# A change to a kernel

A Trainium2 kernel in raw Bass. Each change is traced through the code before it is run; then its result is given, and at the end why.

## The inputs

From the reference program:

~~~python
D_MODEL = 1024
BATCH = 1
SEQ = 512
DEPTH = 1
DEC_BATCH = 1
DEC_SEQ = 64
PAST_LEN = 128
CHUNK = 64
D_CONV = 1024
CONV_A_WIDTH = 3
N_HEADS = 8
HEAD_K = 128
HEAD_V = 128
QK_DIM = N_HEADS * HEAD_K
V_DIM = N_HEADS * HEAD_V
QKV_DIM = 2 * QK_DIM + V_DIM
CONV_QKV_WIDTH = 4
IN_DIM = 3 * D_CONV + QKV_DIM + V_DIM + 2 * N_HEADS + 2 * D_MODEL
N_GROUPS = 4
EXPERTS_PER_GROUP = 8
N_EXPERTS = N_GROUPS * EXPERTS_PER_GROUP
TOP_K = 2
D_EXPERT = 256
EPS = 1e-6
kernel_name = "hybrid_conv_gdn_hmoe_stream_step"
~~~

The reference program's inputs, by name, type and shape:

~~~text
x_prompt: float32 [1, 512, 1024]
x_sample: float32 [1, 64, 1024]
cache_conv_a: float32 [1, 1, 2, 1024]
cache_conv_qkv: float32 [1, 1, 3, 3072]
state_gdn: float32 [1, 1, 8, 128, 128]
norm1_g: float32 [1, 1024]
w_in: float32 [1, 1024, 9232]
conv_a_w: float32 [1, 3, 1024]
w_out_a: float32 [1, 1024, 1024]
conv_qkv_w: float32 [1, 4, 3072]
a_log: float32 [1, 8]
dt_bias: float32 [1, 8]
onorm_g: float32 [1, 128]
w_out_b: float32 [1, 1024, 1024]
w_o: float32 [1, 1024, 1024]
norm2_g: float32 [1, 1024]
w_router_group: float32 [1, 1024, 4]
b_router_group: float32 [1, 4]
w_router_expert: float32 [1, 1024, 32]
b_router_expert: float32 [1, 32]
w_gate: float32 [1, 32, 1024, 256]
w_up: float32 [1, 32, 1024, 256]
w_down: float32 [1, 32, 256, 1024]
final_g: float32 [1024]
~~~

## The kernel

This version passes the check below. Parts that the changes do not touch are left out, as marked.

~~~python
from contextlib import ExitStack
import numpy as np
import concourse.bass as bass
from concourse import mybir
F32 = mybir.dt.float32
F32R = mybir.dt.float32r
I32 = mybir.dt.int32
ALU = mybir.AluOpType
ACT = mybir.ActivationFunctionType
X = mybir.AxisListType.X
P = 128
D = 1024
KC = D // P
# ... lines 14 to 16 left out
UNITS = 5
# ... lines 18 to 55 left out
def encoder_layer(nc, A, O):
# ... lines 57 to 62 left out
    with top:
        def sem(name):
            return top.enter_context(nc.semaphore(name))
# ... lines 66 to 79 left out
        before = const[:, C_BEFORE:C_BEFORE + P]
# ... lines 81 to 88 left out
        small_sb = sb(top, "stats", [P, 64])
        epsq = small_sb[:, 60:62]
# ... lines 91 to 179 left out
        x2 = sb(a2, "x2", [P, UNITS, D])
# ... lines 181 to 197 left out
        g2row = sb(p3, "g2row", [P, D])
# ... lines 199 to 221 left out
        tn = sb(p3, "tn", [P, UNITS, D])
# ... lines 223 to 236 left out
        xb = [sb(p4, f"xb{k}", [P, D]) for k in range(2)]
# ... lines 238 to 259 left out
        x_square, x_root, x_recip, x_scaled = (sem(f"x_{s}") for s in ("square", "root", "recip", "scaled"))
# ... lines 261 to 381 left out
        def gdn_scalar(act, p, g):
# ... lines 383 to 396 left out
            if step == 2 and k == LAST - 1:
                act.wait_ge(s["t_turned"], n)
                w = level_units(k) * P
                act.activation(TT[:, 0:w], wideB[:, 0:w], ACT.Copy).then_inc(s["tt_set"], 1)
            c, step = chunk_at(p)
            if step == 1:
                act.wait_ge(s["tx_done"], 4 * g + c + 1)
                for j, u in enumerate(chunk_units(c)):
                    ins = act.activation(vr[:, U[u]], wideB[:, 512 + j * P:512 + (j + 1) * P], ACT.Copy,
                                         scale=st[:, ST_BRK + u:ST_BRK + u + 1])
# ... lines 407 to 562 left out
        def split_high(act, i, t):
            act.wait_ge(w_in[t % 3], 16 * (3 * i + t // 3 + 1))
            wait(act, proj_done, 2 * TILES * i + 2 * (t - 2))
            act.activation(whi[t % 3][:, :, :], wraw[t % 3][:, :, :], ACT.Copy).then_inc(w_high, 1)
# ... lines 567 to 573 left out
        def proj_scalar(act, p, i, last=False):
# ... lines 575 to 580 left out
            if part == PER - 1 and t < TC:
                act.wait_ge(proj_done, 2 * TILES * i + h + 1)
                src = proj[h % 3]
                if t in (TQ, TK, TV):
                    wait(act, conv_step, 12 * (i - 1) + 4 * (t - TQ) + 4)
                    wait(act, tail_kept, 2 * (i - 1) + 1)
                    for lo, count, first, stream in PIECES[hh]:
                        c = padded(first, stream, 3)
                        ins = act.activation(raw[:, t - TQ, c:c + count], src[:, lo:lo + count], ACT.Copy)
# ... lines 590 to 592 left out
                elif t in (TGA, TGB):
                    wait(act, gate_out, 32 * i)
                    ins = act.activation(gate[t - TGA][:, hh * HALF:(hh + 1) * HALF], src[:, 0:HALF], ACT.Tanh,
                                         scale=0.5)
                else:
                    wait(act, tail_kept, 2 * i)
                    wait(act, a_step, 3 * i)
                    for lo, count, first, stream in PIECES[hh]:
                        c = padded(first, stream, 2)
                        ins = act.activation(ubuf[:, c:c + count], src[:, lo:lo + count], ACT.Copy)
# ... lines 603 to 693 left out
        xT_added, o_back, x2_set, oT_zero = (sem("o_" + k) for k in ("added", "back", "x2", "zero"))
        sq_set, ss_set, wrg_set = (sem(k) for k in ("sq_set", "ss_set", "wrg_set"))
        n_names = "logits out scaled".split()
        nx = {k: sem("n_" + k) for k in n_names}
        p3_in, route, route_act, route_pe, zero_set, zero_out = (sem(k) for k in
                                                                 ("p3_in", "route", "route_act", "route_pe", "zero_set", "zero_out"))
# ... lines 700 to 713 left out
        def root_table(act, column):
            act.activation(small_sb[:, column:column + 1], epsq[:, 1:2], ACT.Sqrt)
# ... lines 716 to 721 left out
        def x_turned_tensor(pe, c):
            pe.wait_ge(x_scaled, c + 1)
# ... lines 724 to 752 left out
        def decays_scalar(act, part):
# ... lines 754 to 759 left out
            act.activation(row[:, 0, :], basb[:, :, 0:HEADS], ACT.Tanh, scale=0.5).then_inc(dec_act, 1)
            act.wait_ge(dec_dve, 3)
            act.activation(row[:, 3, :], row[:, 2, :], ACT.Exp, scale=-1.0).then_inc(dec_act, 1)
# ... lines 763 to 815 left out
        def rows_scalar(act):
            act.wait_ge(s["rows_turned"], 1)
            act.activation(rowt[:, :], small[0:2 * HEADS * UNITS, 128:256], ACT.Copy).then_inc(s["rows_kept"], 1)
# ... lines 819 to 843 left out
        def fill_scalar(act, p):
# ... lines 845 to 847 left out
            if p < YA_PARTS:
                j = 2 * p
                act.activation(xnh[:, j:j + 2, 0:TOK], ya[:, j:j + 2, :], ACT.Copy).then_inc(ya_high, 1)
# ... lines 851 to 853 left out
            if p in YB_AT:
# ... lines 855 to 857 left out
                act.activation(ybh[:, j, :], yb[:, j, :], ACT.Copy).then_inc(yb_high, 1)
# ... lines 859 to 901 left out
        def back_tensor(pe, q, k):
            n = q - 2 * KC
            pe.wait_ge(xT_added, n + 1)
            wait(pe, x2_set, n)
# ... lines 906 to 913 left out
            mm.then_inc(nx["logits"], 1)
# ... lines 915 to 926 left out
        def out_split_high(act, q, k):
# ... lines 928 to 935 left out
            act.activation(whi[w][:, :, :], wraw[w][:, :, :], ACT.Copy).then_inc(p2_high, 1)
# ... lines 937 to 941 left out
        def mix_high(act, q, k):
            m = q - KC
            act.wait_ge(m_sum, m + 1)
            act.activation(mh[:, at(m), :].rearrange("p a m -> p (a m)"), mix[k][:, :], ACT.Copy, scale=0.5)\
               .then_inc(m_high, 1)
        def x2_evict(act, q, k):
# ... lines 948 to 951 left out
            act.activation(x2[:, :, n * P:(n + 1) * P], wideA[:, 0:UW].rearrange("p (u m) -> p u m", m=P),
                           ACT.Copy).then_inc(x2_set, 1)
        def phase2_scalar(act):
            act.wait_ge(s["yb_set"], HEADS)
            act.activation(ybh[:, HEADS - 1, :], yb[:, HEADS - 1, :], ACT.Copy).then_inc(yb_high, 1)
# ... lines 957 to 974 left out
                if q == 3 * KC - 4:
                    weights_high(act, 0, 0, PART_A)
                if q == 3 * KC - 3:
                    weights_high(act, 0, 0, PART_B)
        def mix_a(dve, q):
            dve.wait_ge(g_in[q % 2], 16 * (q // 2 + 1))
            dve.wait_ge(y_done, 2 * q + 2)
            for hh in range(2):
                h = slice(hh * HALF, (hh + 1) * HALF)
                ins = dve.scalar_tensor_tensor(ya[:, q, h], gate[q % 2][:, h], 1.0, proj[(2 * q + hh) % 3][:, 0:HALF],
                                               ALU.add, ALU.mult)
            ins.then_inc(mixed, 1)
        def mix_b(dve, q, k):
            m = q - KC
            if isinstance(q, int):
                dve.wait_ge(g_in[k], 16 * (q // 2 + 1))
            else:
                dve.wait_ge(g_in[k], 8 * (q - k) + 16)
            dve.wait_ge(y_done, 2 * q + 2)
            for hh in range(2):
                h = slice(hh * HALF, (hh + 1) * HALF)
                ins = dve.scalar_tensor_tensor(mix[k][:, h], tg[k][:, h], 1.0, banks[k][hh][:, 0:HALF],
                                               ALU.add, ALU.mult)
            ins.then_inc(mixed, 1)
            dve.wait_ge(mixed, q + 1)
            dve.tensor_tensor(mix[k][:, :], mix[k][:, :], ya[:, at(m), :].rearrange("p a m -> p (a m)"), ALU.add)\
               .then_inc(m_sum, 1)
            dve.wait_ge(m_high, m + 1)
            dve.scalar_tensor_tensor(ml[:, at(m), :].rearrange("p a m -> p (a m)"), mix[k][:, :], 0.5,
                                     mh[:, at(m), :].bitcast(F32).rearrange("p a m -> p (a m)"),
                                     ALU.mult, ALU.subtract).then_inc(m_low, 1)
        def xT_add(dve, q, k):
            n = q - 2 * KC
            dve.wait_ge(g_in[k], 16 * (q // 2 + 1))
            dve.wait_ge(y_done, 2 * q + 2)
            wait(dve, nx["logits"], n - 1)
            for hh in range(2):
                h = slice(hh * HALF, (hh + 1) * HALF)
                ins = dve.tensor_tensor(oT[k][:, h], banks[k][hh][:, 0:HALF], xT[k][:, h], ALU.add)
            ins.then_inc(xT_added, 1)
        def ss_part(dve, q, k):
            n = q - 2 * KC
            dve.wait_ge(sq_set, n + 1)
            dve.tensor_reduce(ss[:, n, :], sqn[k][:, :].rearrange("p (u m) -> p u m", m=P), X, ALU.add)\
               .then_inc(ss_set, 1)
        def phase2_vector(dve):
            yb_low_part(dve, HEADS - 1)
            out_split_low(dve, KC + 1, 1)
            mix_b(dve, KC, 0)
            with dve.Fori(KC // 2 + 1, KC) as j:
                out_split_low(dve, 2 * j, 0)
                mix_b(dve, 2 * j - 1, 1)
                out_split_low(dve, 2 * j + 1, 1)
                mix_b(dve, 2 * j, 0)
            out_split_low(dve, 2 * KC, 0)
            mix_b(dve, 2 * KC - 1, 1)
            out_split_low(dve, 2 * KC + 1, 1)
            dve.wait_ge(p3_in, 48)
            dve.tensor_tensor(wrg[:, :, :], wr[:, :, :], g2col[:, :].unsqueeze(2).to_broadcast([P, KC, LOGITS]), ALU.mult)\
               .then_inc(wrg_set, 1)
            dve.wait_ge(oT_zero, 1)
            for q in range(2 * KC, 3 * KC):
                xT_add(dve, q, q % 2)
                if q + 2 < 3 * KC:
                    out_split_low(dve, q + 2, q % 2)
                if q < 3 * KC - 1:
                    ss_part(dve, q, q % 2)
                if q == 3 * KC - 4:
                    weights_low(dve, 0, 0, PART_A)
                if q == 3 * KC - 3:
                    weights_low(dve, 0, 0, PART_B)
            ss_part(dve, 3 * KC - 1, 1)
        def phase3_scalar(act):
            x2_evict(act, 3 * KC - 1, 1)
            act.wait_ge(nx["logits"], KC)
            act.wait_ge(oT_zero, 1)
            for hh in range(2):
                ins = act.activation(lgT[0:LOGITS, hh * HALF:(hh + 1) * HALF], wideB[0:LOGITS, 512 * hh:512 * hh + HALF],
                                     ACT.Copy)
            ins.then_inc(route_act, 1)
# ... lines 1055 to 1065 stand in the diff
            act.activation(small_sb[:, 55:56], epsq[:, 1:2], ACT.Silu)
            act.wait_ge(x_scaled, 2 * UNITS)
            act.wait_ge(nx["out"], 16)
            weights_high(act, 1, 1, PART_A)
            weights_high(act, 1, 1, PART_B)
        def phase3_tensor(pe):
            pe.wait_ge(route_act, 1)
            for c in range(UNITS):
                mm = pe.transpose(small[:, LOGITS * c:LOGITS * (c + 1)], lgT[0:LOGITS, U[c]], ident[0:LOGITS, 0:LOGITS])
            mm.then_inc(route_pe, 1)
            pe.wait_ge(route, R_PAIRS)
            E = EXPERTS
            pairs = r32[0][:, :, :].rearrange("p u e -> p (u e)")
            pe.matmul(proj[0][:, 0:UNITS * E], before, pairs, start=True, stop=False)
            for j in range(1, UNITS):
                pe.matmul(proj[0][:, E * j:E * UNITS], ones, pairs[:, 0:E * (UNITS - j)], start=False,
                          stop=(j == UNITS - 1))
            mm = pe.matmul(proj[1][:, 0:UNITS * E], ones, pairs, start=True, stop=True)
            mm.then_inc(route_pe, 1)
        def phase3_vector(dve):
            dve.wait_ge(ss_set, KC)
            dve.tensor_reduce(small_sb[:, 0:UNITS], ss[:, :, :].rearrange("p q u -> p u q"), X, ALU.add)\
               .then_inc(ss_set, 1)
            dve.wait_ge(x_root, 2 * UNITS)
            dve.reciprocal(small_sb[:, 16:16 + UNITS], small_sb[:, 8:8 + UNITS]).then_inc(x_recip, UNITS)
            dve.wait_ge(x_recip, 2 * UNITS)
            dve.wait_ge(route_pe, 1)
            chain = [0]
            def link(ins):
                chain[0] += 1
                ins.then_inc(route, 1)
                dve.wait_ge(route, chain[0])
            def over(ap, axis, shape):
                return ap.unsqueeze(axis).to_broadcast(shape)
            def first_largest(values, count, top_row, index_row, tmp, chosen):
                shape = [P, UNITS, count]
                iota = over(misc[:, M_IOTA:M_IOTA + count], 1, shape)
                link(dve.tensor_reduce(r5[:, top_row, :], values, X, ALU.max))
                link(dve.tensor_tensor(tmp, values, over(r5[:, top_row, :], 2, shape), ALU.is_equal))
                link(dve.scalar_tensor_tensor(tmp, tmp, -64.0, iota, ALU.mult, ALU.add))
                link(dve.tensor_reduce(r5[:, index_row, :], tmp, X, ALU.min))
                link(dve.scalar_tensor_tensor(chosen, iota, -64.0, over(r5[:, index_row, :], 2, shape),
                                              ALU.add, ALU.is_equal))
            n = GROUPS + EXPERTS
            link(dve.tensor_tensor(lg[:, :, :], small[:, 0:UNITS * n].rearrange("p (u n) -> p u n", n=n),
                                   over(small_sb[:, 16:16 + UNITS], 2, [P, UNITS, n]), ALU.mult))
            link(dve.tensor_tensor(lg[:, :, :], lg[:, :, :], over(misc[:, M_RBIAS:M_RBIAS + n], 1, [P, UNITS, n]),
                                   ALU.add))
            first_largest(lg[:, :, 0:GROUPS], GROUPS, 0, 1, r4[1][:, :, :], r4[0][:, :, :])
            link(dve.tensor_tensor(r4[0][:, :, :], r4[0][:, :, :],
                                   over(misc[:, M_VALID:M_VALID + UNITS], 2, [P, UNITS, GROUPS]), ALU.mult))
            shape4 = [P, UNITS, GROUPS, PER_GROUP]
            def grouped(t):
                return t.rearrange("p u (g e) -> p u g e", g=GROUPS)
            link(dve.tensor_tensor(grouped(r32[0][:, :, :]), grouped(lg[:, :, GROUPS:n]), over(r4[0][:, :, :], 3, shape4),
                                   ALU.mult))
            link(dve.tensor_reduce(r8[0][:, :, :], r32[0][:, :, :].rearrange("p u (g e) -> p u e g", g=GROUPS), X,
                                   ALU.add))
            first_largest(r8[0][:, :, :], PER_GROUP, 4, 5, r8[4][:, :, :], r8[1][:, :, :])
            link(dve.scalar_tensor_tensor(r8[2][:, :, :], r8[1][:, :, :], -3.0e38, r8[0][:, :, :], ALU.mult, ALU.add))
            first_largest(r8[2][:, :, :], PER_GROUP, 6, 7, r8[4][:, :, :], r8[3][:, :, :])
            for k, chosen in ((0, r8[1]), (1, r8[3])):
                link(dve.tensor_tensor(grouped(pair[:, k, :, :]), over(r4[0][:, :, :], 3, shape4),
                                       over(chosen[:, :, :], 2, shape4), ALU.mult))
            link(dve.tensor_tensor(r32[0][:, :, :], pair[:, 0, :, :], pair[:, 1, :, :], ALU.add))
            assert chain[0] == R_PAIRS, chain
            link(dve.tensor_tensor(r4[2][:, :, :], lg[:, :, 0:GROUPS], over(r5[:, 0, :], 2, [P, UNITS, GROUPS]),
# ... lines 1133 to 1138 stand in the diff
            shape = [P, UNITS, E]
            earlier = proj[0][:, 0:UNITS * E].rearrange("p (u e) -> p u e", e=E)
            total = ex[:, 0, :]
            link(dve.tensor_copy(rank0[:, :], earlier[:, :, 0]))
            for u in range(UNITS):
                ins = dve.tensor_scalar(pick0[:, u, :], misc[:, M_IOTA:M_IOTA + BR], rank0[:, u:u + 1], r32[0][:, u, 0:1],
                                        ALU.is_equal, ALU.mult)
            ins.then_inc(pick_set, 1)
            link(dve.tensor_reduce(total, proj[1][:, 0:UNITS * E].rearrange("p (u e) -> p e u", e=E), X, ALU.add))
            link(dve.tensor_tensor_scan(ex[:, 2, :], ones[:, 0:E], total, 0.0, ALU.mult, ALU.add))
            link(dve.tensor_tensor(ex[:, 2, :], ex[:, 2, :], total, ALU.subtract))
            link(dve.tensor_tensor(r32[1][:, :, :], earlier, over(ex[:, 2, :], 1, shape), ALU.add))
            link(dve.tensor_tensor(pick[:, :, :, :], pair[:, :, :, :], over(r32[1][:, :, :], 1, both), ALU.mult))
# ... lines 1152 to 1157 stand in the diff
            link(dve.tensor_copy(slot_x[:, :], ex[:, 4, :]))
            link(dve.tensor_scalar(ex[:, 1, :], total, float(BR), None, ALU.is_gt))
            for k in range(2, (TOK - 1) // BR + 1):
                link(dve.scalar_tensor_tensor(ex[:, 1, :], total, float(BR * k), ex[:, 1, :], ALU.is_gt, ALU.add))
            link(dve.tensor_tensor_scan(ex[:, 3, :], ones[:, 0:E], ex[:, 1, :], 0.0, ALU.mult, ALU.add))
            link(dve.tensor_copy(table[0:1, TB_COUNT:TB_COUNT + 1], ex[0:1, 3, E - 1:E]))
            link(dve.tensor_tensor(ex[:, 3, :], ex[:, 3, :], ex[:, 1, :], ALU.subtract))
            dve.wait_ge(route_act, 3)
            link(dve.tensor_reduce(r5[:, 2, :], r4[3][:, :, :], X, ALU.add))
            link(dve.scalar_tensor_tensor(r5[:, 3, :], r5[:, 9, :], 1.0, r5[:, 2, :], ALU.add, ALU.mult))
            link(dve.reciprocal(coef[:, 0, :], r5[:, 3, :]))
            link(dve.tensor_tensor(coef[:, 1, :], coef[:, 0, :], r5[:, 9, :], ALU.mult))
            iota_e = misc[:, M_IOTA:M_IOTA + E]
            link(dve.tensor_tensor(ex[:, 4, :], ex[:, 3, :], iota_e, ALU.subtract))
            link(dve.tensor_scalar(ex[:, 4, :], ex[:, 4, :], float(E - 1), float(BR), ALU.add, ALU.mult))
            link(dve.scalar_tensor_tensor(r32[1][:, :, :], earlier, float(BR), over(ex[:, 4, :], 1, shape),
                                          ALU.is_ge, ALU.mult))
            link(dve.tensor_tensor(r32[1][:, :, :], r32[1][:, :, :], earlier, ALU.add))
            link(dve.scalar_tensor_tensor(r32[1][:, :, :], over(iota_e, 1, shape), float(BR), r32[1][:, :, :],
                                          ALU.mult, ALU.add))
            link(dve.tensor_tensor(pick[:, :, :, :], pair[:, :, :, :], over(r32[1][:, :, :], 1, both), ALU.mult))
            link(dve.tensor_reduce(r5[:, 10:12, :], pick[:, :, :, :], X, ALU.add))
            link(dve.tensor_copy(slot_y[:, :].rearrange("p (k u) -> p k u", k=2), r5[:, 10:12, :]))
            one = [1, OVER, E]
            further = misc[0:1, M_IOTA:M_IOTA + OVER]
            link(dve.tensor_tensor(bt[0:1, 0, :, :], over(ex[0:1, 3, :], 1, one), over(further, 2, one), ALU.is_le))
            link(dve.tensor_reduce(brow[0:1, 0, :], bt[0:1, 0, :, :], X, ALU.add))
            link(dve.tensor_scalar(brow[0:1, 0, :], brow[0:1, 0, :], -1.0, None, ALU.add))
            link(dve.tensor_copy(table[0:1, TB_EXPERT:TB_EXPERT + OVER], brow[0:1, 0, :]))
            link(dve.tensor_tensor(bt[0:1, 1, :, :], over(misc[0:1, M_IOTA:M_IOTA + E], 1, one),
                                   over(brow[0:1, 0, :], 2, one), ALU.is_equal))
            link(dve.scalar_tensor_tensor(ex[0:1, 5, :], ex[0:1, 3, :], -float(BR), ex[0:1, 2, :], ALU.mult, ALU.add))
            link(dve.tensor_tensor(bt[0:1, 2, :, :], bt[0:1, 1, :, :], over(ex[0:1, 5, :], 1, one), ALU.mult))
            link(dve.tensor_reduce(brow[0:1, 1, :], bt[0:1, 2, :, :], X, ALU.add))
            link(dve.scalar_tensor_tensor(brow[0:1, 2, :], further, float(BR), brow[0:1, 1, :], ALU.mult, ALU.add))
            link(dve.tensor_scalar(brow[0:1, 2, :], brow[0:1, 2, :], float(BR), float(SLOTS), ALU.add, ALU.min))
            link(dve.tensor_copy(table[0:1, TB_ROW:TB_ROW + OVER], brow[0:1, 2, :]))
            assert chain[0] == ROUTE_STEPS, chain
        HIDDEN_AT, DOWN_AT = 9, 12
        def rows_turned(pe, b, k, arrived=None):
            pe.wait_ge(*(arrived or (e_x[k], 8 * (b - k) + 16 * k)))
            wait(pe, e_xl, b)
            v = xb[k][0:BR, :].rearrange("s (p c) -> s c p", c=KC)
            for c in range(KC):
                mm = pe.transpose(wideA[:, c * P:c * P + BR], v[:, c, :], ident[0:BR, 0:BR])
            mm.then_inc(e_xt, 1)
        def gate_up(pe, b, k, r, hidden=None, between=None):
            pe.wait_ge(e_lows[PART_A], b + 1)
            pe.wait_ge(e_xl, b + 1)
            wait(pe, e_hid, b - 1)
            for j in range(3 * KC):
                c, term = divmod(j, 3)
                if hidden and j == HIDDEN_AT:
                    hidden()
                if j == DOWN_AT:
                    if between:
                        between()
                    pe.wait_ge(e_lows[PART_B], b + 1)
                x = (xbh, xbl, xbh)[term][k][:, c, :]
                w = (ehi[k], ehi[k], elo[r])[term][:, 0:GU].rearrange("p (w c n) -> p w c n", w=2, c=KC)[:, :, c, :]
                mm = pe.matmul(proj[k][0:BR, :].rearrange("p (w n) -> p w n", w=2), x, w, start=(j == 0),
                               stop=(j == 3 * KC - 1))
            mm.then_inc(e_gu, 1)
        def hidden_turned(pe, b, k):
            pe.wait_ge(e_hid, b + 1)
            wait(pe, e_hl, b)
            v = hid[k][0:BR, :].rearrange("s (p c) -> s c p", c=2)
            for c in range(2):
                mm = pe.transpose(proj[2][:, c * BR:(c + 1) * BR], v[:, c, :], ident[0:BR, 0:BR])
            mm.then_inc(e_ht, 1)
        def down(pe, b, k, r):
            pe.wait_ge(e_hl, b + 1)
            pe.wait_ge(e_lows[PART_D], b + 1)
            wait(pe, e_y, b)
            for n in range(2):
                for j in range(6):
                    c, term = divmod(j, 3)
                    x = (hth, htl, hth)[term][k][:, c, :]
                    w = (ehi[k], ehi[k], elo[r])[term][:, GU + c * D + 512 * n:GU + c * D + 512 * (n + 1)]
                    mm = pe.matmul(wideB[0:BR, 512 * n:512 * (n + 1)], x, w, start=(j == 0), stop=(j == 5))
# ... lines 1238 to 1256 left out
        def first_rows(pe):
            pe.wait_ge(pick_set, 1)
            pe.wait_ge(x_scaled, 2 * UNITS)
            for c in range(KC):
                for u in range(UNITS):
                    v = tn[:, u, :].rearrange("s (p c) -> s c p", c=KC)
# ... lines 1263 to 1288 left out
        def weights_high(act, b, r, part, arrived=None):
# ... lines 1290 to 1303 left out
            act.activation(part_of(ehi[k], part), part_of(eraw[r], part), ACT.Copy).then_inc(e_highs[part], 1)
# ... lines 1305 to 1311 left out
        def rows_high(act, b, k):
            act.wait_ge(e_xt, b + 1)
            act.activation(xbh[k][:, :, :], turned_rows, ACT.Copy).then_inc(e_xh, 1)
# ... lines 1315 to 1322 left out
        def hidden_high(act, b, k):
            act.wait_ge(e_ht, b + 1)
            act.activation(hth[k][:, :, :], turned_hidden, ACT.Copy).then_inc(e_hh, 1)
        def y_copy(act, b, k, stored=None):
# ... lines 1327 to 1331 left out
            act.activation(yout[k][0:BR, :], wideB[0:BR, :], ACT.Copy).then_inc(e_y, 1)
# ... lines 1333 to 1387 left out
        def phase4_vector(dve):
# ... lines 1389 to 1405 left out
            dve.tensor_copy(small_sb[0:1, 59:60], epsq[0:1, 1:2]).then_inc(o_kept, 1)
        def phase5_scalar(act):
            root_table(act, 58)
            for c in range(UNITS):
# ... lines 1410 to 1412 left out
                act.activation(fsq[r, :], fx[c][r, :], ACT.Square, accum_out=small_sb[r, c:c + 1]).then_inc(x_square, 1)
                act.wait_ge(x_square, UNITS + c + 1)
                act.activation(small_sb[r, 8 + c:9 + c], small_sb[r, c:c + 1], ACT.Sqrt, scale=1.0 / D,
# ... lines 1416 to 1419 left out
        def y_final(act, c):
            act.wait_ge(x_scaled, 2 * UNITS + c + 1)
            act.dma_start(O["y"][c * P:c * P + frames(c).stop, :], fx[c][frames(c), :]).then_inc(f_out, 16)
        def normed(dve, c):
            r = frames(c)
            dve.wait_ge(x_root, 2 * UNITS + c + 1)
            dve.reciprocal(small_sb[r, 16 + c:17 + c], small_sb[r, 8 + c:9 + c]).then_inc(x_recip, 1)
            dve.wait_ge(x_recip, 2 * UNITS + c + 1)
            dve.scalar_tensor_tensor(fx[c][r, :], fx[c][r, :], small_sb[r, 16 + c:17 + c], fgrow[r, :], ALU.mult,
                                     ALU.mult).then_inc(x_scaled, 1)
        def phase5_vector(dve):
            dve.wait_ge(p3_in, 16 * (UNITS + 4))
# ... lines 1432 to 1466 left out
        def _(sp):
# ... lines 1468 to 1541 left out
            sp.dma_start(wr[:, :, :], A["w_router"]).then_inc(p3_in, 16)
            sp.dma_start(g2col[:, :], A["g2col"]).then_inc(p3_in, 16)
            xT_load(2 * KC + 1, 1)
            sp.dma_start(g2row[:, :], A["g2row"]).then_inc(p3_in, 16)
# ... lines 1546 to 1549 left out
            sp.wait_ge(x2_set, 8)
            sp.dma_start(scr_x2.rearrange("(c p) d -> p c d", p=P), x2[:, :, :]).then_inc(nx["out"], 16)
# ... lines 1552 to 1560 left out
                if not (isinstance(b, int) and b + RING >= EXPERTS):
                    sp.wait_ge(e_gu, b + 1)
                    gate_up_load(b + RING, r, e_w[r])
            for b in range(RING):
                expert_loads(b, b)
            with sp.Fori(1, EXPERTS // RING - 1) as i:
                for r in range(RING):
                    expert_loads(RING * i + r, r)
            expert_loads(EXPERTS - RING, 0)
            y_store(EXPERTS - 4, 0)
            sp.wait_ge(e_dn, EXPERTS - 3)
            for c in range(UNITS):
                rows = frames(c).stop
                sp.dma_start(fx[c][0:rows, :], scr_x2[c * P:c * P + rows, :]).then_inc(p3_in, 16)
            sp.dma_start(fgrow[:, :], A["final_row"]).then_inc(p3_in, 16)
            for b in range(EXPERTS - 3, EXPERTS):
                y_store(b, b % 2)
            def further(j):
                e = sp.value_load(table[0:1, at(j + TB_EXPERT)], min_val=0, max_val=EXPERTS - 1)
                r = sp.value_load(table[0:1, at(j + TB_ROW)], min_val=0, max_val=SLOTS)
                sp.wait_ge(e_y, j + EXPERTS)
                sp.dma_start(xb[0][0:BR, :], scr_rows[at(r, BR), :]).then_inc(e_w[FURTHER], 16)
                gate_up_load(e, FURTHER, e_w[FURTHER])
                down_load(e, FURTHER, e_w[FURTHER])
                sp.wait_ge(e_y, j + (EXPERTS + 1))
                sp.dma_start(scr_y[at((j + EXPERTS) * BR, BR), :], yout[0][0:BR, :]).then_inc(e_out[0], 16)
            further_blocks(sp, further)
            sp.wait_ge(f_out, 16 * UNITS)
            sp.wait_ge(s["s_out"], 32 * HEADS)
            sp.wait_ge(tails_out, 16)
        @block.gpsimd
        def _(pool):
            pool.memset(epsq[:, 0:1], EPS * P)
            pool.memset(epsq[:, 1:2], EPS).then_inc(zeroed, 1)
            pool.wait_ge(zeroed, 1)
            pool.memset(xin[4][STREAM:P, :], 0.0).then_inc(zeroed, 1)
            pool.wait_ge(zeroed, 2)
            pool.memset(zero[:, :], 0.0).then_inc(zero_set, 1)
            pool.wait_ge(zero_set, 1)
            pool.wait_ge(x_scaled, UNITS)
            pool.memset(raw[:, :, 0:3], 0.0)
            pool.memset(ubuf[:, 0:2], 0.0)
            pool.memset(sq[0:16, TOK:UW], 0.0)
            pool.memset(sil[:, :, TOK:UW], 0.0).then_inc(zeroed, 1)
            pool.wait_ge(par_in, 16 * 3)
            proj_pool(pool, 0)
            tails_pool(pool, 0, 0)
            tails_pool(pool, 0, 1)
            pool.wait_ge(dec_dve, DEC_STEPS)
            pool.wait_ge(dec_act, DEC_ACTS)
            pool.wait_ge(s["rows_out"], 16)
            row_load(pool, 0)
            proj_pool(pool, 1)
            gdn_pool(pool, 0)
            tails_pool(pool, 1, 0)
            tails_pool(pool, 1, 1)
            with pool.Fori(2, HEADS) as i:
                proj_pool(pool, i)
                gdn_pool(pool, i - 1)
                tails_pool(pool, i, 0)
                tails_pool(pool, i, 1)
            gdn_pool(pool, HEADS - 1, last=True)
            pool.wait_ge(tail_kept, 2 * HEADS)
            pool.dma_start(O["tails"], tails[:, :, :]).then_inc(tails_out, 16)
            pool.wait_ge(s["s_out"], 32 * HEADS)
            pool.wait_ge(tails_out, 16)
            def first_experts(b, gate=None):
                for piece, load in enumerate((gate_in, up_in, down_in)):
                    if gate:
                        pool.wait_ge(gate[0], gate[1] + gate[2] * piece)
                    load(pool, b, b, first_in[b])
            pool.wait_ge(s["yb_set"], HEADS)
            first_experts(1, (mixed, KC + 2, 1))
            first_experts(2, (mixed, KC + 5, 1))
            pool.wait_ge(y_done, 4 * KC)
            pool.wait_ge(m_low, KC)
            pool.memset(lgT[0:LOGITS, TOK:UW], 0.0)
            pool.memset(oT[0][:, TOK:UW], 0.0)
            pool.memset(oT[1][:, TOK:UW], 0.0).then_inc(oT_zero, 1)
            first_experts(0, (y_done, 4 * KC + 2, 2))
# ... lines 1641 to 1661 stand in the diff
                wait(pool, e_xt, b - 1)
                pool.indirect_dma_start(
                    xb[k][0:BR, :], None, scr_rows[0:SLOTS, :],
                    bass.IndirectOffsetOnAxis(slot_x[0:BR, b:b + 1], axis=0),
                    bounds_check=SLOTS - 1, oob_is_err=False).then_inc(e_x[k], 16)
            pool.wait_ge(route, R_PLACES + 3)
            pool.wait_ge(oT_zero, 3)
            for b in range(1, 3):
                rows_in(b)
            for b in range(EXPERTS):
                if b + 3 < EXPERTS:
                    rows_in(b + 3)
            pool.wait_ge(route, ROUTE_STEPS)
            pool.wait_ge(e_out[0], 8 * EXPERTS)
            pool.wait_ge(e_out[1], 8 * EXPERTS)
            pool.wait_ge(o_kept, 1)
            pool.wait_ge(zero_out, 16 * (OVER + 1))
            for c in range(UNITS):
                rows = frames(c).stop
                for k in range(2):
                    pool.indirect_dma_start(
                        fy[k][c][0:rows, :], None, scr_y[:, :],
                        bass.IndirectOffsetOnAxis(slot_y[0:rows, k * UNITS + c:k * UNITS + c + 1], axis=0))\
                        .then_inc(pool_in[c], 16)
        @block.scalar
        def _(act):
            act.wait_ge(zeroed, 1)
            root_table(act, 56)
            for c in range(UNITS + 2):
                if c < UNITS:
                    act.wait_ge(x_in[c], 16)
                    if c == 4:
                        act.wait_ge(zeroed, 2)
                    wait(act, x_square, c)
                    act.activation(sqx[:, :], xin[c][:, :], ACT.Square, accum_out=small_sb[:, c:c + 1])\
                       .then_inc(x_square, 1)
                    act.wait_ge(x_square, c + 1)
                    act.activation(small_sb[:, 8 + c:9 + c], small_sb[:, c:c + 1], ACT.Sqrt, scale=1.0 / D,
                                   bias=epsq[:, 1:2]).then_inc(x_root, 1)
                if c > 1:
                    act.wait_ge(x_turned, c - 1)
                    act.activation(xnh[:, :, (c - 2) * P:(c - 1) * P], wide(c)[:, :].rearrange("p (k m) -> p k m", k=KC),
                                   ACT.Copy).then_inc(x_high, 1)
                if c == 3:
                    split_high(act, 0, 0)
            split_high(act, 0, 1)
            act.wait_ge(par_in, 16 * 3)
            act.activation(w16h[:, :, :], w16[:, :, :], ACT.Copy).then_inc(ba_w, 1)
            act.wait_ge(zeroed, 3)
            act.wait_ge(ba_w, 2)
            for p in range(POS):
                proj_scalar(act, p, 0)
                if DECAY_AT.get(p) is not None:
                    decays_scalar(act, DECAY_AT[p])
                if p == ROWS_AT:
                    rows_scalar(act)
            act.wait_ge(zero_out, 16)
            for p in range(POS):
                both_scalar(act, p, 1, 0)
            with act.Fori(2, HEADS - 1) as i:
                for p in range(POS):
                    both_scalar(act, p, i, i - 1)
            for p in range(POS):
                both_scalar(act, p, HEADS - 1, HEADS - 2, last=True)
            for p in range(POS):
                if p == 0:
                    fill_scalar(act, p)
                gdn_scalar(act, p, HEADS - 1)
                if p > 0:
                    fill_scalar(act, p)
            phase2_scalar(act)
            phase3_scalar(act)
            phase4_scalar(act)
            phase5_scalar(act)
        @block.vector
        def _(dve):
            for c in range(UNITS + 2):
                if c < UNITS:
                    dve.wait_ge(x_root, c + 1)
                    dve.reciprocal(small_sb[:, 16 + c:17 + c], small_sb[:, 8 + c:9 + c]).then_inc(x_recip, 1)
                    dve.wait_ge(x_recip, c + 1)
                    if c == 0:
                        dve.wait_ge(g1_in, 16)
                    dve.scalar_tensor_tensor(xin[c][:, :], xin[c][:, :], small_sb[:, 16 + c:17 + c], g1row[:, :],
                                             ALU.mult, ALU.mult).then_inc(x_scaled, 1)
# ... lines 1747 to 1825 left out
def kernel(x_prompt, x_sample, cache_conv_a, cache_conv_qkv, state_gdn, norm1_g, w_in, conv_a_w, w_out_a,
# ... lines 1827 to 1849 left out
    arrays = {
# ... lines 1851 to 1860 left out
        "g2row": spread(norm2_g[0]),
# ... lines 1862 to 1884 left out
~~~

## The check

Each version is built for the chip and then run in the instruction-level simulator with its race detector on. The run must end, and the outputs must be finite and agree with the reference within bounds. A version can fail by a data race, a semaphore race, a deadlock, NaN or inf, wrong values, a read of memory that it has not written, or a refusal by the build. The simulator fills memory that was never written with NaN and refuses most reads of bytes that still belong to an earlier tile.

## Change 1, to the kernel above

~~~diff
--- before.py
+++ after.py
@@ -1055,11 +1055,6 @@
             act.wait_ge(ss_set, KC + 1)
             act.activation(small_sb[:, 8:8 + UNITS], small_sb[:, 0:UNITS], ACT.Sqrt, scale=1.0 / D, bias=epsq[:, 1:2])\
                .then_inc(x_root, UNITS)
-            act.wait_ge(x_recip, 2 * UNITS)
-            act.wait_ge(x2_set, KC)
-            for c in range(UNITS):
-                act.activation(tn[:, c, :], x2[:, c, :], ACT.Copy, scale=small_sb[:, 16 + c:17 + c])\
-                   .then_inc(nx["scaled"], 1)
             act.wait_ge(route, R_GAP)
             act.activation(r4[3][:, :, :], r4[2][:, :, :], ACT.Exp).then_inc(route_act, 1)
             act.activation(r5[:, 9, :], r5[:, 8, :], ACT.Exp).then_inc(route_act, 1)
@@ -1133,6 +1128,12 @@
                                    ALU.subtract))
             link(dve.tensor_tensor(r5[:, 8, :], r5[:, 6, :], r5[:, 4, :], ALU.subtract))
             assert chain[0] == R_GAP, chain
+            def normed_unit(c):
+                dve.scalar_tensor_tensor(tn[:, c, :], x2[:, c, :], small_sb[:, 16 + c:17 + c], g2row[:, :],
+                                         ALU.mult, ALU.mult).then_inc(x_scaled, 1)
+            dve.wait_ge(x2_set, KC)
+            for c in range(2):
+                normed_unit(c)
             dve.wait_ge(route_pe, 2)
             E = EXPERTS
             both = [P, 2, UNITS, E]
@@ -1152,6 +1153,8 @@
             link(dve.tensor_reduce(r5[:, 10:12, :], pick[:, :, :, :], X, ALU.add))
             link(dve.tensor_copy(slot_row[:, :].rearrange("p (k u) -> p k u", k=2), r5[:, 10:12, :]))
             assert chain[0] == R_PLACES, chain
+            for c in range(2, UNITS):
+                normed_unit(c)
             place = misc[:, M_PLACE:M_PLACE + 1]
             link(dve.tensor_scalar(ex[:, 4, :], total, place, 4.0 * SLOTS, ALU.is_le, ALU.mult))
             link(dve.scalar_tensor_tensor(ex[:, 4, :], ex[:, 2, :], place, ex[:, 4, :], ALU.add, ALU.add))
@@ -1641,21 +1644,17 @@
             pool.wait_ge(y_done, 6 * KC)
             pool.wait_ge(ss_set, KC)
             first_experts(3)
-            pool.wait_ge(p3_in, 48)
-            for c in range(UNITS):
-                pool.wait_ge(nx["scaled"], c + 1)
-                pool.tensor_tensor(tn[:, c, :], tn[:, c, :], g2row[:, :], ALU.mult).then_inc(x_scaled, 1)
-            pool.wait_ge(x_scaled, 2 * UNITS)
-            for k in range(2):
-                pool.memset(xb[k][:, :], 0.0).then_inc(oT_zero, 1)
             pool.wait_ge(route, R_PLACES)
             for c in range(UNITS):
                 rows = frames(c).stop
+                pool.wait_ge(x_scaled, UNITS + c + 1)
                 for k in range(2):
                     pool.indirect_dma_start(
                         scr_rows[0:SLOTS, :],
                         bass.IndirectOffsetOnAxis(slot_row[0:rows, k * UNITS + c:k * UNITS + c + 1], axis=0),
                         tn[0:rows, c, :], None).then_inc(spread_rows, 16)
+            for k in range(2):
+                pool.memset(xb[k][:, :], 0.0).then_inc(oT_zero, 1)
             pool.wait_ge(spread_rows, 16 * 2 * UNITS)
             def rows_in(b):
                 k = b % 2
~~~

### Trace

1. The diff, hunk by hunk.
 - Hunk 1, `phase3_scalar`: removes the waits `x_recip >= 2 * UNITS` and `x2_set >= KC`, five ACT copies from `x2` into `tn` scaled by `small_sb[:, 16+c]`, and five increments of `nx["scaled"]`.
 - Hunk 2, `phase3_vector` after the `R_GAP` assert: adds `normed_unit(c)`, which reads `x2`, `small_sb` and `g2row`, writes `tn` and increments `x_scaled`. It adds a wait on `x2_set`, then units 0 and 1.
 - Hunk 3, after the `R_PLACES` assert: adds units 2, 3 and 4.
 - Hunk 4, Pool: removes the wait `p3_in >= 48`, the waits on `nx["scaled"]`, five in-place multiplies of `tn` by `g2row`, and the wait `x_scaled >= 2 * UNITS`. It adds `x_scaled >= UNITS + c + 1` per scatter unit and moves the `xb` memsets behind the scatters.

2. Hunk 1, the lost waits. After the block ACT does `act.wait_ge(route, R_GAP)` and reads `r4[2]` and `r5[:, 8, :]`, both DVE results counted by `route`. Does ACT lose order against the reciprocal's read of `small_sb[:, 8:13]`, which phase 5 overwrites? DVE waits `x_recip >= 10` before its first `link`, and ACT waits for `route` at `R_GAP`, so that read is behind ACT. The lost `x2_set` wait concerned ACT's own evictions, which ACT no longer reads. Closed.

3. Is anything left waiting on `nx["scaled"]`? The printed waiter was Pool's `pool.wait_ge(nx["scaled"], c + 1)`, removed with the increments. The semaphore is still created through `n_names`, which costs nothing new. Some SP and phase 4 lines are left out; no printed line waits on this name.

4. Hunk 2, sources of the new operation.
 - `x2`: ACT's `x2_evict` increments `x2_set` once for each of 8 chunks, each covering all units in a column slice. `dve.wait_ge(x2_set, KC)` needs 8, so all 1024 columns are written for every unit.
 - `small_sb[:, 16:21]`: the reciprocal increments `x_recip` by 5, from 5 to 10, and `dve.wait_ge(x_recip, 2 * UNITS)` follows. The Trainium skill's VectorE page warns that a same-engine scalar read without a semaphore is stale; here that wait stands between.
 - `g2row`: SP loads `wr`, `g2col`, `g2row`, adding 16 each to `p3_in`, total 48. Can another load supply part of the 48? Phase 5 waits for `16 * (UNITS + 4)` = 144. Five `fx` loads and `fgrow` give 96, leaving exactly these three loads for 48. DVE already did `dve.wait_ge(p3_in, 48)` in `phase2_vector`, so all three have landed.

5. Legality. `scalar_tensor_tensor` has output `[128, 1024]`, two SBUF inputs of that shape, and a `[128, 1]` pointer scalar. All start at partition 0, so the quadrant hazard of two SBUF inputs does not arise. All are F32 by the printed style; `normed` in phase 5 has the same operand form. The arithmetic is (x2 · r) · g2, the same product and order as copy-with-scale followed by the Pool multiply. The helper name does not replace `normed`, which is separate.

6. The write of `tn` moves from ACT to DVE. Could `tn` share bytes with phase 2 buffers whose users DVE has not waited for? ACT's old write stood after `nx["logits"] >= KC`, `oT_zero >= 1` and `ss_set >= KC + 1`. DVE waits `x_root >= 2 * UNITS`, whose increment comes from the ACT Sqrt behind all of those waits. It also waits `route_pe >= 1` and `x2_set >= KC`. Thus DVE has every completion that the ACT write had, including its own earlier operations seen through `ss_set`. No ordering is lost, whatever the overlay.

7. `x_scaled` by hand. The first phase leaves 5, all from DVE. Units 0 and 1 make 6 and 7 after `R_GAP`; units 2, 3 and 4 make 8, 9 and 10 after `R_PLACES`. Can different increments meet one Pool wait? All come from DVE. The Trainium skill's PSUM page gives VectorE a strict FIFO queue, and engine-attached increments fire at completion. For c = 0 the wait is 6 and is met by unit 0; c = 2 needs 8 and unit 2; c = 4 needs 10 and unit 4. Phase 5 uses 11 through 15, still above the old total. The mapping holds.

8. Does the interleaving disturb the route chain? `normed_unit` does not call `link`, so `chain[0]` and the asserts keep their values. At hunk 2 the following instructions touch `earlier`, `rank0` and `pick0`, none an output of `normed_unit`. At hunk 3 the preceding `slot_row` copy is waited by its `link`; the next one reads `total` and `place`. `normed_unit` writes only `tn`, and no printed routing operation reads it.

9. Deadlock check. DVE at hunk 2 waits for `x2_set` 8. The last eviction is `x2_evict(act, 3 * KC - 1, 1)`, first in `phase3_scalar`, before anything that needs `route`. DVE then waits `route_pe >= 2`; PE gives it after `route >= R_PAIRS`, already passed. ACT reaches `act.wait_ge(x_scaled, 2 * UNITS)` after its exponentials. DVE supplies unit 4 before its own `dve.wait_ge(route_act, 3)`, and ACT issues those three before the `x_scaled` wait. PE's `first_rows` waits for `pick_set` and 10; both come from DVE without phase 4 work. No cycle appears.

10. Readers guarded by `x_scaled >= 10`. ACT waits for it and for `nx["out"]` before `weights_high(act, 1, 1, ...)`, which suggests that the weight area reuses bytes of `x2` or `g2row`. Does 10 still cover their last readers? The new DVE operation is the only normalisation reader of both, and its increment is at completion. The store of `x2` remains covered by `nx["out"]`. If anything the cover is direct now. `first_rows` reads all of `tn` after 10.

11. Pool's scatter. For c = 0: `route >= R_PLACES` covers `slot_row`, and `x_scaled >= 6` covers `tn[:, 0, :]`. DVE meanwhile writes units 2 to 4, disjoint free-axis slices. For c = 4 the wait is 10. No later printed instruction writes `tn` in phase 3. Does `scr_rows` lose an ordering with its zero fill, formerly inherited through ACT? ACT's `zero_out >= 16` precedes its `x_root` increment, DVE waits that, and Pool waits DVE's `route`. The inherited order remains.

12. The moved memsets. `xb[0]` and `xb[1]` are cleared after the last `x_scaled` wait, which is again 10, so any overlay with the normalisation inputs is as safe as before. Could they overwrite `tn` while the scatter DMAs still read it? `tn` was filled before the old memsets and scattered after them in a passing version, so the buffers are disjoint. Could a gather enter `xb` before its clear? `pool.wait_ge(oT_zero, 3)` stands before `rows_in(1)`: the count is 1 from `oT`, then 2 and 3 from these memsets. The first load, `rows_in(1)`, writes `xb[1]`, and `rows_in(2)` writes `xb[0]`, both after 3. Block 0 takes its rows from `tn` by `first_rows`, not by `rows_in`. DVE's earlier wait `oT_zero >= 1` is met by the `oT` memset, since the others come later on Pool.

13. Weighing. No printed access loses its guard, and no count changes its total. The riskiest new access is DVE's write of `tn`, with its read of the last `x2` columns; `dve.wait_ge(x2_set, KC)` with the earlier `dve.wait_ge(x_root, 2 * UNITS)` closes it. The scatter is closed by `pool.wait_ge(x_scaled, UNITS + c + 1)`. The remaining doubt is in unprinted phase 4 and SP lines. The forecast is a pass.

Verdict before the run: it passes the check (chance of passing: 91 in 100).

### Result

The version passed the check. It also gave the right result on a Trainium2 chip.

## Why change 1 passed

A near version read memory that it had not written, or went out of bounds:

~~~text
RuntimeError: Attempt to read data for sbuf tensor g2row (id: 95) accessed memory that's potentially conflicting with
  - xb1 (line 67, 
~~~

From that version to this one:

~~~diff
--- before.py
+++ after.py
@@ -1645,6 +1645,4 @@
             pool.wait_ge(ss_set, KC)
             first_experts(3)
-            for k in range(2):
-                pool.memset(xb[k][:, :], 0.0).then_inc(oT_zero, 1)
             pool.wait_ge(route, R_PLACES)
             for c in range(UNITS):
@@ -1656,4 +1654,6 @@
                         bass.IndirectOffsetOnAxis(slot_row[0:rows, k * UNITS + c:k * UNITS + c + 1], axis=0),
                         tn[0:rows, c, :], None).then_inc(spread_rows, 16)
+            for k in range(2):
+                pool.memset(xb[k][:, :], 0.0).then_inc(oT_zero, 1)
             pool.wait_ge(spread_rows, 16 * 2 * UNITS)
             def rows_in(b):
~~~

The easiest place to break was the clear of `xb`. DVE's `normed_unit` now reads `g2row[:, :]` for units 2, 3 and 4 only after `R_PLACES`, while Pool clears `xb[0]` and `xb[1]`. `g2row` comes from `sb(p3, ...)` and `xb` from `sb(p4, ...)`, and the near version's message shows that `g2row` and `xb1` share bytes.

That version put `pool.memset(xb[k][:, :], 0.0)` right after `first_experts(3)`, ahead of every new `x_scaled` wait. Nothing held the clear until the DVE reads were over, so the simulator refused a read of `g2row`; the message does not print the instruction, but `normed_unit` is the only printed reader of `g2row`.

Here the memsets follow the scatter loop on Pool. Its last trip runs `pool.wait_ge(x_scaled, UNITS + c + 1)` with c = 4, a wait for 10. The count is 5 before this phase, and the five DVE increments bring it to 10, the last from unit 4. Every read of `g2row` has therefore completed before `xb` is written. `pool.wait_ge(oT_zero, 3)` still keeps `rows_in(1)` behind both clears.

The deciding rule, that most reads of bytes another tensor has since taken are refused, this one included, comes from the check and the message. The overlap itself comes from the message, since the allocation scopes are left out.

The trace in hindsight. The forecast was right. Step 12 decided it: it placed the memsets after the last `x_scaled` wait, 10, and so made any overlay with the normalisation inputs safe. It kept the overlay hypothetical; the near version's message confirms it for `g2row` and `xb1`. One clause of step 13 is false: "no count changes its total" does not hold for `nx["scaled"]`, which now ends at 0 instead of 5. It does no harm, since no printed line waits on that semaphore any more, as step 3 says. Step 10 rested on a guess, "which suggests that the weight area reuses bytes", and step 11 on `scr_rows` fill lines that are left out, as does the doubt about unprinted phase 4 and SP lines in step 13. The simulator pass settles these for the simulator, and the correct chip result shows no harm in that run.

To carry over. When a computation moves to another engine and finishes later, find every write to memory that may share bytes with its inputs, a memset of a later phase's buffer included, and check that it waits for the last of the moved reads, here `x_scaled` 10.
